# A change to a kernel

A Trainium2 kernel in raw Bass. Each change is traced through the code before it is run; then its result is given, and at the end why.

## The inputs

From the reference program:

~~~python
D_MODEL = 1024
BATCH = 1
SEQ = 512
DEPTH = 1
EPS = 1e-6
MLA_HEADS = 8
QK_NOPE = 64
QK_ROPE = 32
QK_HEAD = QK_NOPE + QK_ROPE
V_HEAD = 64
Q_LORA = 256
KV_LORA = 128
ROPE_THETA = 10000.0
Q_BLOCK = 128
RWKV_HEADS = 8
RWKV_HEAD = 64
RWKV_DIM = RWKV_HEADS * RWKV_HEAD
DECAY_LORA = 64
AAA_LORA = 64
GATE_LORA = 128
GN_EPS = 64e-5
PEER_HEADS = 8
N_KEYS = 128
N_EXPERTS = N_KEYS * N_KEYS
D_KEY = 256
HALF_KEY = D_KEY // 2
TOPK_HALF = 16
TOPK = 16
PEER_BLOCK = 64
N_BRANCH = 2
MLA_IN = Q_LORA + KV_LORA + QK_ROPE
RWKV_IN = 3 * RWKV_DIM + DECAY_LORA + AAA_LORA + GATE_LORA
GATE_IN = N_BRANCH * D_MODEL
IN_DIM = MLA_IN + RWKV_IN + GATE_IN
N_MOD = 6
N_MEM = 256
BLOCK = 128
FOX_HEADS = 8
FOX_HD = 64
SWA_HEADS = 8
SWA_KV_HEADS = 2
SWA_HD = 64
WINDOW = 128
MEM_HEADS = 4
MEM_HD = 128
N_BRANCH_2 = 3
N_EXPERTS_2 = N_KEYS * N_KEYS
PEER_QD = 256
PEER_TOPK = 16
PEER_CHUNK = 128
NEG_INF = -1e30
FOX_W = FOX_HEADS * FOX_HD
SWA_W = SWA_HEADS * SWA_HD
def setup_inputs(seed=0):
    out = dict(first_inputs(seed))
    for name, value in second_inputs(seed + 1).items():
        if name != "x":
            out[name + "_2"] = value
    return out
def setup_inputs(seed=0):
    import zlib
    import numpy as np
    out = dict(_drawn_inputs(seed))
    spreads = {}
    factors = {'norm_mix': 4.233,
     'q_a_norm': 8.0,
     'w_uq': 3.4,
     'kv_a_norm': 8.0,
     'q_norm': 8.0,
     'k_norm': 8.0,
     'w_decay_up': 25.36,
     'w_aaa_up': 3.107,
     'aaa_base': 5.052,
     'k_k': 63.072,
     'k_a': 6.852,
     'r_k': 3.221,
     'ln_x_w': 62.384,
     'ln_x_b': 64.0,
     'norm_ffn': 33.328,
     'norm1_g_2': 6.217,
     'b_gate_2': 64.0,
     'fox_q_g_2': 35.367,
     'fox_k_g_2': 34.523,
     'swa_q_g_2': 31.282,
     'swa_k_g_2': 30.807,
     'swa_sinks_2': 40.504,
     'mem_norm_g_2': 8.0,
     'mem_q_g_2': 21.927,
     'mem_k_g_2': 25.319,
     'norm2_g_2': 64.0,
     'decay_base': 3.85,
     'w_query': 2.755,
     'sub_keys1': 2.858,
     'sub_keys2': 2.8,
     'expert_down': 3.497,
     'expert_up': 2.895}
    for name, (base, spread) in spreads.items():
        noise = np.random.default_rng([zlib.crc32(name.encode()), seed]).standard_normal(out[name].shape)
        drawn = base * np.exp(spread * noise) if base else spread * noise
        out[name] = jnp.asarray(drawn.astype(out[name].dtype))
    for name, factor in factors.items():
        out[name] = (out[name] * factor).astype(out[name].dtype)
    return out
~~~

## The kernel

This version passes the check below. Parts that the changes do not touch are left out, as marked.

~~~python
import numpy as np
import concourse.bass as bass
from concourse import mybir
from contextlib import ExitStack
F32 = mybir.dt.float32
F32R = mybir.dt.float32r
U32 = mybir.dt.uint32
I32 = mybir.dt.int32
ALU = mybir.AluOpType
ACT = mybir.ActivationFunctionType
AX = mybir.AxisListType.X
ds = bass.ds
P = 128
S = 512
D = 1024
TT = S // P
DC = D // P
# ... lines 18 to 20 left out
MH, NOPE, ROPE, VH = 8, 64, 32, 64
# ... lines 22 to 26 left out
FH, FD = 8, 64
SH, SG, SD = 8, 2, 64
GH, GD = 4, 128
NMEM = 256
Y_FQ, Y_FK, Y_FV, Y_SQ, Y_SKV, Y_MQ, Y_FF, Y_GATE, Y_N = 0, 4, 8, 12, 16, 18, 22, 23, 47
# ... lines 32 to 36 left out
        self.eng, self.sem, self.n = eng, sem, 0
# ... lines 38 to 51 left out
class Room:
    def __init__(self, nc, stack, name):
        self.nc, self.stack, self.name, self.sems = nc, stack, name, []
        stack.callback(lambda: [nc.gpsimd.sem_clear(s) for s in self.sems])
    def sb(self, name, shape, dt=F32):
        return self.stack.enter_context(self.nc.sbuf_tensor(f"{self.name}_{name}", shape, dt))
    def ps(self, name, shape=(P, 512), dt=F32):
        return self.stack.enter_context(self.nc.psum_tensor(f"{self.name}_{name}", list(shape), dt))
    def sem(self, *names):
        got = [self.stack.enter_context(self.nc.semaphore(f"{self.name}_{n}")) for n in names]
        self.sems += got
        return got[0] if len(got) == 1 else got
# ... lines 64 to 72 left out
def load_stage(nc, name, pairs):
    with ExitStack() as stack:
        r = Room(nc, stack, name)
        loaded = r.sem("loaded")
        with nc.Block() as block:
            @block.sync
            def _(sp):
                for dst, src in pairs:
                    sp.dma_start(dst, src).then_inc(loaded, 16)
                sp.wait_ge(loaded, 16 * len(pairs))
# ... lines 83 to 138 left out
class FirstTile:
    def __init__(self, r):
        self.tile, self.landed, self.count = r.sb("first_tile", [P, DC, P]), r.sem("first_landed"), 0
    def fetch(self, sp, w_dram):
        sp.dma_start(self.tile[:], w_dram[0]).then_inc(self.landed, 16)
        self.count += 1
# ... lines 145 to 253 left out
        self.gather, self.first, self.count = gather, first, last - first
# ... lines 255 to 277 left out
class AdaBeside:
    def __init__(self, r, k, w_ada, bcol, mod, first, sc):
        self.k, self.w_ada, self.bcol, self.mod, self.first, self.sc = k, w_ada, bcol, mod, first, sc
# ... lines 281 to 286 left out
    def load(self, sp, i, h):
        sp.wait_ge(self.used, 2 * i + h + 1)
        src = self.w_ada[self.first:, :, h * DC // 2:(h + 1) * DC // 2]
        sp.dma_start(self.w[h][:], src[ds(i, 1)].rearrange("a p c n -> (a p) c n")).then_inc(self.w_ready[h], 16)
# ... lines 291 to 310 left out
        at = slice(4 * self.first, 4 * (self.first + self.groups))
        dve.wait_ge(self.product_ready, self.groups + 1)
        dve.tensor_tensor(self.mod[:, at], self.ps[:, 0:4 * self.groups], self.bcol[:, at], ALU.add)
def norm_stage(nc, name, k, src, chunks, width, gain, dst, shift=None, tokens=S, beats=None, fetch=None):
    beats = (beats or Beats()).over(2)
    with ExitStack() as stack:
# ... lines 317 to 320 left out
        with nc.Block(no_gpsimd_drain=True) as block:
# ... lines 322 to 329 left out
            def _(act):
                for c in range(chunks):
                    act.activation(sq[:, c, :], src[:, c, :], ACT.Square).then_inc(sq_ready, 1)
# ... lines 333 to 358 left out
def project_stage(nc, name, k, w_dram, act_in, kc, chunks, dst, tokens=S, add=None, ada=None, beats=None):
    hosting = beats is not None
    beats = (beats or Beats()).over(chunks)
    with ExitStack() as stack:
# ... lines 363 to 378 left out
        with nc.Block() as block:
# ... lines 380 to 383 left out
            def _(sp):
                def body(n, q, i):
                    sp.wait_ge(split, n + 1)
                    src = w_dram[n] if isinstance(n, int) else w_dram[ds(n, 1)].rearrange("a p c e -> (a p) c e")
                    sp.dma_start(raw[q % 2][:], src).then_inc(w_ready[q % 2], 16)
# ... lines 389 to 459 left out
def project_beside_stage(nc, name, w_dram, act_in, kc, chunks, dst, tokens, beats, first, add=None):
    beats = beats.over(chunks)
# ... lines 462 to 507 left out
def latent_norms_stage(nc, k, jobs, loads, landed):
    with ExitStack() as stack:
# ... lines 510 to 514 left out
        with nc.Block() as block:
            @block.sync
            def _(sp):
                for dst, src in loads:
                    sp.dma_start(dst, src).then_inc(landed, 16)
            @block.scalar
            def _(act):
                at = 0
                for src, _, _ in jobs:
                    for c in range(src.shape[1]):
                        act.activation(sq[:, at, :], src[:, c, :], ACT.Square).then_inc(sq_ready, 1)
# ... lines 526 to 530 left out
            def _(pe):
                at = 0
                for j, (src, _, _) in enumerate(jobs):
                    n = src.shape[1]
# ... lines 535 to 540 left out
            def _(dve):
# ... lines 542 to 545 left out
                for j, (src, _, gain) in enumerate(jobs):
                    dve.wait_ge(root_ready, j + 1)
                    link(dve.reciprocal(rstd[:, j], mean[:, j]))
                    for c in range(src.shape[1]):
                        dve.scalar_tensor_tensor(src[:, c, :], src[:, c, :], gain[:, c:c + 1], rstd[:, j], ALU.mult, ALU.mult)
def mla_heads_stage(nc, k, z, g, cq, ckv, held, landed, count, qT, kT, v_tp, spare):
    with ExitStack() as stack:
        r = Room(nc, stack, "mlah")
# ... lines 554 to 560 left out
        rot = spare[:, 0:4, :].rearrange("p a (g n) -> p a g n", n=16)
        ps = [r.ps(f"ps{u}") for u in range(4)]
        pt = [r.ps(f"pt{u}") for u in range(2)]
        made, taken, sums, roots, heads, turned, turned_used, reduced, sines, chain = r.sem(
            "made", "taken", "sums", "roots", "heads", "turned", "turned_used", "reduced", "sines", "chain")
# ... lines 566 to 570 left out
        with nc.Block() as block:
            @block.tensor
            def _(pe):
                pe.wait_ge(landed, 16 * count)
                for t in range(TT):
                    tok = slice(t * P, t * P + P)
                    if t:
                        pe.wait_ge(taken, t)
# ... lines 579 to 584 left out
                pe.wait_ge(taken, TT)
                for n in range(2 * MH):
                    src, h = (q, n) if n < MH else (kk, n - MH)
                    pe.wait_ge(heads, TT if n < MH else TT + 1)
                    if n >= 2:
                        pe.wait_ge(turned_used, n - 1)
                    for t in range(TT):
                        last = pe.transpose(pt[n % 2][0:QH, t * P:(t + 1) * P], src[:, t, h, :], k.ident[:])
                    last.then_inc(turned, 1)
            @block.scalar
            def _(act):
# ... lines 596 to 599 left out
                for n in range(2 * MH):
                    dst, h = (qT, n) if n < MH else (kT, n - MH)
                    act.wait_ge(turned, n + 1)
                    act.activation(dst[:, h, :], pt[n % 2][0:QH, :], ACT.Copy).then_inc(turned_used, 1)
            @block.vector
            def _(dve):
# ... lines 606 to 620 left out
                for t in range(TT):
# ... lines 622 to 628 left out
                    link.announce(dve.tensor_copy(kr[:, t, :], pt[0][:, 0:ROPE]), taken, t + 1)
# ... lines 630 to 652 left out
                for t in range(TT):
                    x1, x2 = q[:, t, :, NOPE:NOPE + 16], q[:, t, :, NOPE + 16:QH]
                    sin, cos = bcast(trig[:, 0, t], MH, 1), bcast(trig[:, 1, t], MH, 1)
                    dve.tensor_tensor(r4[:, 0, t], x1, cos, ALU.mult)
                    dve.tensor_tensor(r4[:, 1, t], x2, sin, ALU.mult)
                    dve.tensor_tensor(r4[:, 2, t], x1, sin, ALU.mult)
                    link(dve.tensor_tensor(r4[:, 3, t], x2, cos, ALU.mult))
                    dve.tensor_tensor(x1, r4[:, 0, t], r4[:, 1, t], ALU.subtract)
                    link.announce(dve.tensor_tensor(x2, r4[:, 2, t], r4[:, 3, t], ALU.add), heads, t + 1)
                x1, x2 = kr[:, :, 0:16], kr[:, :, 16:32]
                sin, cos = trig[:, 0], trig[:, 1]
                dve.tensor_tensor(rot[:, 0, 0:TT], x1, cos, ALU.mult)
                dve.tensor_tensor(rot[:, 1, 0:TT], x2, sin, ALU.mult)
                dve.tensor_tensor(rot[:, 2, 0:TT], x1, sin, ALU.mult)
                link(dve.tensor_tensor(rot[:, 3, 0:TT], x2, cos, ALU.mult))
# ... lines 668 to 680 stand in the diff
        tiles = list(spare) + [r.sb(f"p{u}", [P, 512])[:] for u in range(5 - len(spare))]
        p, pT = tiles[0:3], tiles[3:5]
        nmax, total, inv = r.sb("nmax", [P, N]), r.sb("total", [P, N]), r.sb("inv", [P, N])
        esink = r.sb("esink", [P, N])
# ... lines 685 to 691 stand in the diff
        with nc.Block(no_gpsimd_drain=True) as block:
            @block.gpsimd
            def _(pool):
                beats.pool(pool)
            @block.sync
            def _(sp):
                for dst, src in loads:
                    sp.dma_start(dst, src).then_inc(loaded, 16)
                if fetch:
# ... lines 701 to 706 stand in the diff
                    sp.wait_ge(saved, 16 * len(saves))
            @block.tensor
            def _(pe):
                if loads:
                    pe.wait_ge(loaded, 16 * len(loads))
                def score(n):
# ... lines 713 to 718 stand in the diff
                        last = pe.matmul(out, more[0], more[1], start=False, stop=True)
                    last.then_inc(scored, 1)
                def turn(n):
                    pe.wait_ge(weighed, n + 1)
                    if n >= 2:
                        pe.wait_ge(copied, n - 1)
                    for j in range(width[n] // P):
# ... lines 726 to 737 stand in the diff
                    if step < N:
                        score(step)
                    if 2 <= step < N + 2:
                        turn(step - 2)
                    if 3 <= step < N + 3:
                        weigh_values(step - 3)
                    beats.pe(pe, step)
            @block.scalar
            def _(act):
                if loads:
                    act.wait_ge(loaded, 16 * len(loads))
                for step in range(N + 4):
                    if step < N:
                        n = step
                        act.wait_ge(maxed, n + 1)
                        if n >= 3:
# ... lines 754 to 760 stand in the diff
                            act.activation(esink[:, n:n + 1], sinks[:, h:h + 1], ACT.Exp,
                                           bias=nmax[:, n:n + 1]).then_inc(sunk, 1)
                    if 2 <= step < N + 2:
                        n = step - 2
                        act.wait_ge(turned, n + 1)
                        if n >= 2:
                            act.wait_ge(summed, n - 1)
                        act.activation(pT[n % 2][:, 0:width[n]], pt[n % 2][:, 0:width[n]], ACT.Copy).then_inc(copied, 1)
                    beats.act(act, step)
            @block.vector
            def _(dve):
                link = Chain(dve, chain)
                masked = [0]
                if loads:
                    dve.wait_ge(loaded, 16 * len(loads))
                def peak(n):
                    bias, w, h = items[n][2], width[n], items[n][4]
                    if n == sunk_from:
                        dve.wait_ge(sinks_loaded, 16 * len(sunk_loads))
                    dve.wait_ge(scored, n + 1)
                    if bias is not None:
                        part = ps[n % SC][:, w - bias.shape[-1]:w]
# ... lines 783 to 803 stand in the diff
                    if 1 <= step <= N:
                        weigh(step - 1)
                    if 4 <= step:
                        take(step - 4)
                    beats.dve(dve, step)
def rwkv_prepare_stage(nc, k, z, g, cols, hT, KR, rk, sgate, mid_e, end_e):
    with ExitStack() as stack:
        r = Room(nc, stack, "rprep")
        d = r.sb("d", [P, 14, S])
        kk, kh, b = d[:, 0:4, :], d[:, 4:8, :], d[:, 8:12, :]
        ld, a, c, eprev = [r.sb(n, [P, RP, S]) for n in ("ld", "a", "c", "eprev")]
        einc, eneg = hT[:, 0:4, :], hT[:, 4:8, :]
# ... lines 816 to 818 left out
        loaded, shifted, squashed, products, gated, used, squares, norms, roots, cums, exps, chain = r.sem(
            "loaded", "shifted", "squashed", "products", "gated", "used", "squares", "norms", "roots", "cums", "exps", "chain")
        with nc.Block() as block:
            @block.sync
            def _(sp):
                sp.dma_start(lora[0:64, :], g["w_decay_up"]).then_inc(loaded, 16)
                sp.dma_start(lora[64:128, :], g["w_aaa_up"]).then_inc(loaded, 16)
            @block.tensor
            def _(pe):
                pe.wait_ge(loaded, 32)
# ... lines 829 to 838 left out
            def _(act):
# ... lines 840 to 842 left out
                for m in range(8):
                    act.wait_ge(products, m + 1)
                    dst, base = (ld, cols("decay_base")) if m < 4 else (a, cols("aaa_base"))
                    act.activation(dst[:, m % 4, :], ps[m][:], ACT.Sigmoid, bias=base[:, m % 4:m % 4 + 1]).then_inc(gated, 1)
# ... lines 847 to 903 left out
def rwkv_turn_stage(nc, k, z, g, KR, rk, kkT, bT, kdT, vT, bonus):
    with ExitStack() as stack:
        r = Room(nc, stack, "rturn")
# ... lines 907 to 909 left out
        loaded, turned, copied, summed = r.sem("loaded", "turned", "copied", "summed")
        kz, rr, vz = z[:, Z_K:Z_V, :], z[:, Z_R:Z_K, :], z[:, Z_V:Z_WA, :]
        units = [(src, dst, m) for src, dst in ((vz, vT), (rr, bT), (None, kkT), (kz, kdT)) for m in range(RP)]
        with nc.Block() as block:
            @block.sync
            def _(sp):
                sp.dma_start(sel[:], g["pair_sel"]).then_inc(loaded, 16)
            @block.tensor
            def _(pe):
                for n, (src, _, m) in enumerate(units):
                    if n >= 4:
                        pe.wait_ge(copied, n - 3)
                    for t in range(TT):
                        data = KR[:, m, t, 0, :] if src is None else src[:, m, t * P:(t + 1) * P]
                        last = pe.transpose(pt[n % 4][:, t * P:(t + 1) * P], data, k.ident[:])
                    last.then_inc(turned, 1)
                pe.wait_ge(loaded, 16)
# ... lines 927 to 931 left out
            def _(dve):
                for n, (_, dst, m) in enumerate(units):
                    dve.wait_ge(turned, max(n + 1, RP + 1 if n >= 3 * RP else 0))
                    dve.tensor_copy(dst[:, m, :, :], pt[n % 4][:].rearrange("p (t n) -> p t n", n=P)).then_inc(copied, 1)
                dve.wait_ge(summed, 1)
                dve.tensor_copy(bonus[:], pb[:, 0:TT * RH].rearrange("p (t h) -> p t h", h=RH))
def rwkv_solve_stage(nc, k, g, KR, Bd, Kd, kkT, bT, kdT, vT, mid_e, end_e, y):
    with ExitStack() as stack:
        r = Room(nc, stack, "rsolve")
# ... lines 941 to 946 left out
        bank = [r.ps(f"bank{u}") for u in range(8)]
        loaded, made, taken, ready = r.sem("loaded", "made", "taken", "ready")
        STEPS = 27
        N, NT, X, X1, WU, RtT, PTI, Z = Md, MdT, Moff, Md, MdT, Pa, Pb, Pd
# ... lines 951 to 983 left out
        with nc.Block() as block:
            @block.sync
            def _(sp):
                sp.dma_start(masks[:], g["masks"].rearrange("m p n -> p m n")).then_inc(loaded, 16)
                sp.dma_start(id64[:], g["id64"]).then_inc(loaded, 16)
            @block.tensor
            def _(pe):
                pe.wait_ge(ready, 1)
                n = 0
                for c in range(TT):
                    for step in range(STEPS):
                        if step in ALTERNATE:
                            needed = n - 6 if step in FROM_INPUTS else n - 2 * (step > 23)
                            if needed > 0:
                                pe.wait_ge(taken, needed)
# ... lines 999 to 1009 left out
                        for hf in range(2):
                            pe.wait_ge(taken, n - 1)
# ... lines 1012 to 1016 left out
            def _(dve):
                dve.wait_ge(loaded, 32)
# ... lines 1019 to 1026 left out
                for c in range(TT):
                    for step in range(STEPS):
                        for hf in range(2):
# ... lines 1030 to 1048 left out
                            elif step in (5, 6, 8, 9, 11, 13, 15, 16, 18, 21):
                                dst = {5: Pa, 6: Pb, 8: Pc, 9: Pd, 11: Pa, 13: N, 15: Pa, 16: Pb, 18: Pc, 21: X1}[step]
# ... lines 1051 to 1068 left out
                            ins.then_inc(taken, 1)
                            n += 1
def rwkv_finish_stage(nc, k, g, y, v_tp, bonus, sgate, oT, bufs):
    with ExitStack() as stack:
# ... lines 1073 to 1077 left out
        loaded, gates, vars_, roots, rows, turned, chain = r.sem("loaded", "gates", "vars", "roots", "rows", "turned", "chain")
        with nc.Block() as block:
            @block.sync
            def _(sp):
                sp.dma_start(lnw[:], g["ln_x_w"].to_broadcast([P, S])).then_inc(loaded, 16)
                sp.dma_start(lnb[:], g["ln_x_b"].to_broadcast([P, S])).then_inc(loaded, 16)
                sp.dma_start(wg[:], g["w_gate_up"]).then_inc(loaded, 16)
            @block.tensor
            def _(pe):
                pe.wait_ge(loaded, 48)
# ... lines 1088 to 1102 left out
            def _(dve):
# ... lines 1104 to 1114 left out
                dve.wait_ge(loaded, 48)
# ... lines 1116 to 1128 left out
def merge_stage(nc, name, z, gate0, branches, out, kc=4, bias=None, tokens=S, beats=None, fetch=None):
    nb = len(branches)
    beats = (beats or Beats()).over(nb * DC)
    with ExitStack() as stack:
# ... lines 1133 to 1136 left out
        made, taken, squashed, chain = r.sem("made", "taken", "squashed", "chain")
        w_ready = [[r.sem(f"w_ready{i}_{u}") for u in range(2)] for i in range(nb)]
        with nc.Block(no_gpsimd_drain=True) as block:
# ... lines 1140 to 1161 left out
            def _(pe):
                for m in range(DC):
                    for i, (_, o) in enumerate(branches):
                        pe.wait_ge(w_ready[i][m % 2], 16 * (m // 2 + 1))
                        n = nb * m + i
                        if n >= 5:
                            pe.wait_ge(taken, n - 4)
# ... lines 1169 to 1173 left out
            def _(dve):
                link = Chain(dve, chain)
                for m in range(DC):
                    for i in range(nb):
# ... lines 1178 to 1180 left out
                        dve.tensor_tensor(part[:, i, :], ps[n % 5][:, 0:tokens], z[:, gate0 + i * DC + m, :], ALU.mult).then_inc(taken, 1)
                        if i == nb - 1:
                            dve.wait_ge(taken, n + 1)
# ... lines 1184 to 1192 left out
class Choice:
    def __init__(self, r, g, gather, qT, keys_in, keys_of):
# ... lines 1195 to 1206 left out
        self.loaded, self.scored, self.scores_read, self.centred, self.exped, self.chain = r.sem(
            "keys_loaded", "scored", "scores_read", "centred", "exped", "choice_chain")
    def load(self, sp):
        sp.dma_start(self.keys[:], self.keys_in).then_inc(self.loaded, 16)
        sp.dma_start(self.iota[:], self.g["iota16"].to_broadcast([P, K16])).then_inc(self.loaded, 16)
    def scores(self, pe, j, at, i):
        n = LISTED * j + i
        if n == 0:
            pe.wait_ge(self.loaded, 32)
# ... lines 1216 to 1236 left out
    def piece(self, dve, link, j, t, i):
# ... lines 1238 to 1240 left out
        if i < LISTED:
            n = LISTED * j + i
            if n == 0:
                dve.wait_ge(self.loaded, 32)
# ... lines 1245 to 1289 left out
def choose_stage(nc, name, k, g, gather, qT, keys_in, keys_of, tiles, beats, saves):
    beats = beats.over(PIECES * len(tiles))
    with ExitStack() as stack:
        r = Room(nc, stack, name)
        choice = Choice(r, g, gather, qT, keys_in, keys_of)
        saved = r.sem("saved")
        with nc.Block(no_gpsimd_drain=True) as block:
# ... lines 1297 to 1300 left out
            def _(sp):
                choice.load(sp)
                for dst, src in saves:
                    sp.dma_start(dst, src).then_inc(saved, 16)
                sp.wait_ge(saved, 16 * len(saves))
# ... lines 1306 to 1326 left out
def query_stage(nc, name, k, g, gather, w_dram, hT, qT, tokens, keys_in, keys_of, tiles, rows, beats, later, first, load=None):
# ... lines 1328 to 1330 left out
    beats, later = beats.over(rest), later.over(max(PIECES * (len(tiles) - 1), 1))
# ... lines 1332 to 1427 left out
    beats = beats.over(1)
# ... lines 1429 to 1442 left out
def head_norm_stage(nc, name, row_pick, chunks, tokens=S, beats=None, forget=None, spare=None):
    N = len(chunks)
    beats = (beats or Beats()).over(2 * N)
    with ExitStack() as stack:
# ... lines 1447 to 1452 left out
        loaded, ones_ready, squared, summed, mean_ready, rooted, inverted, spread, done, chain = r.sem(
            "loaded", "ones_ready", "squared", "summed", "mean_ready", "rooted", "inverted", "spread", "done", "chain")
        with nc.Block(no_gpsimd_drain=True) as block:
# ... lines 1456 to 1459 left out
            def _(sp):
                sp.dma_start(pick, row_pick[0:2 * N, 0:N, :]).then_inc(loaded, 16)
# ... lines 1462 to 1477 left out
            def _(pe):
                pe.wait_ge(ones_ready, 1)
                for n, (_, _, width, _, _) in enumerate(chunks):
                    pe.wait_ge(squared, n + 1)
                    pe.matmul(mean[0:2 * N, 0:tokens], ones[width][:, 2 * (N - n):2 * (2 * N - n)], sq[n % 2][:],
                              start=n == 0, stop=n == N - 1).then_inc(summed, 1)
                    beats.pe(pe, n)
                pe.wait_ge(loaded, 16)
# ... lines 1486 to 1492 left out
            def _(dve):
# ... lines 1494 to 1507 left out
                for n in range(N):
# ... lines 1509 to 1511 left out
                dve.wait_ge(summed, N)
                dve.tensor_scalar(rstd[:], mean[0:2 * N, 0:tokens], EPS, None, ALU.add).then_inc(mean_ready, 1)
                dve.wait_ge(rooted, 1)
                dve.reciprocal(rstd[:], rstd[:]).then_inc(inverted, 1)
                for n in range(N):
                    chunk, dst = chunks[n][0], chunks[n][4]
                    dve.wait_ge(spread, n + 1)
                    dve.scalar_tensor_tensor(dst, chunk, gains[:, n:n + 1], ps[n % 4][:, 0:tokens], ALU.mult, ALU.mult).then_inc(done, 1)
                    beats.dve(dve, N + n)
def turn_stage(nc, name, k, units, beats=None):
    beats = (beats or Beats()).over(len(units))
    with ExitStack() as stack:
        r = Room(nc, stack, name)
        pt = [r.ps(f"pt{u}") for u in range(4)]
        turned, copied = r.sem("turned", "copied")
        with nc.Block(no_gpsimd_drain=True) as block:
# ... lines 1528 to 1535 left out
            def _(pe):
                for n, (srcs, _) in enumerate(units):
                    if n >= 4:
                        pe.wait_ge(copied, n - 3)
                    for j, src in enumerate(srcs):
                        last = pe.transpose(pt[n % 4][:, j * P:(j + 1) * P], src, k.ident[:])
# ... lines 1542 to 1544 left out
            def _(dve):
                for n, (srcs, dst) in enumerate(units):
                    dve.wait_ge(turned, n + 1)
                    dve.tensor_copy(dst, pt[n % 4][:, 0:len(srcs) * P].rearrange("p (t n) -> p t n", n=P)).then_inc(copied, 1)
                    beats.dve(dve, n)
class Forget:
# ... lines 1551 to 1563 left out
    def dve_first(self, dve):
        self.link = link = Chain(dve, self.chain)
        dve.memset(self.ones[:], 1.0)
        link.announce(dve.tensor_scalar(self.v[:], self.z[0:FH, Y_FF, :], self.bias, None, ALU.add), self.raised, 1)
# ... lines 1568 to 1586 left out
HALF = S // 2
HTILES = TT // 2
def tiles_of(chunk):
    return [chunk[:, t * P:(t + 1) * P] for t in range(chunk.shape[-1] // P)]
def memory_halves(hT):
    return hT[:, :, 0:NMEM], hT[:, :, NMEM:2 * NMEM]
def memory_stages(nc, k, ins, cols, hT, mv, beats, first_tile):
    mT, mkv = memory_halves(hT)
    norm_stage(nc, "mn", k, mT, DC, D, cols("mem_norm_g_2"), mT, tokens=NMEM, beats=beats["mn"],
               fetch=lambda sp: first_tile.fetch(sp, ins["w_mem_kv"]))
    project_beside_stage(nc, "mp", ins["w_mem_kv"], mT, DC, DC, mkv, NMEM, beats["mp"], first_tile)
    head_norm_stage(nc, "mh", ins["row_pick"], [(mkv[:, i, :], cols("mem_k_g"), GD, 1.0, mkv[:, i, :]) for i in range(4)],
                    tokens=NMEM, beats=beats["mh"])
    turn_stage(nc, "mt", k, [(tiles_of(mkv[:, 4 + i, :]), mv[:, i]) for i in range(4)], beats=beats["mt"])
# ... lines 1601 to 1606 left out
def second_mixer(nc, k, ins, cols, past, xT, hT, room, memory, half, beats, first_tile):
    own = lambda stage: f"{stage}h{half}"
    now = slice(half * HALF, (half + 1) * HALF)
    other = slice((1 - half) * HALF, (2 - half) * HALF)
    first = half * HTILES
    here = lambda t: slice((t - first) * P, (t - first + 1) * P)
    x, h = xT[:, :, now], hT[:, :, now]
    norm_stage(nc, own("n3"), k, x, DC, D, cols("norm1_g_2"), h, tokens=HALF, beats=beats["n3"],
               fetch=lambda sp: first_tile.fetch(sp, ins["w_in_2"]))
    z, gates = room[:, 0:Y_GATE, :], room[:, 0:3 * DC, :]
    foxT, swaT, memT = hT[:, 0:4, other], hT[:, 4:8, other], room[:, 3 * DC:3 * DC + 4, :]
    project_beside_stage(nc, own("p2"), ins["w_in_2"], h, DC, Y_GATE, z, HALF, beats["p2"], first_tile)
    with ExitStack() as parts:
        a = Room(nc, parts, own("parts"))
        fox_k, swa_k, v = a.sb("fox_k", [P, 4, now.stop]), a.sb("swa_k", [P, now.stop]), a.sb("v", [P, 5, now.stop // P, P])
        heads = [(z[:, Y_FQ + i, :], cols("fox_q_g"), FD, FD ** -0.5, z[:, Y_FQ + i, :]) for i in range(4)]
        heads += [(z[:, Y_FK + i, :], cols("fox_k_g"), FD, 1.0, fox_k[:, i, now]) for i in range(4)]
        heads += [(z[:, Y_SQ + i, :], cols("swa_q_g"), SD, SD ** -0.5, z[:, Y_SQ + i, :]) for i in range(4)]
        heads += [(z[:, Y_SKV, :], cols("swa_k_g"), SD, 1.0, swa_k[:, now])]
        heads += [(z[:, Y_MQ + i, :], cols("mem_q_g"), GD, GD ** -0.5, z[:, Y_MQ + i, :]) for i in range(4)]
        fq, fk = a.sb("fq", [66, FH // 2, HALF]), a.sb("fk", [66, FH // 2, now.stop])
        with ExitStack() as rates:
            forget = Forget(Room(nc, rates, own("forget")), z, cols("b_forget")[0:FH], fq[:], fk[:], past.low, past.last_sum, now)
            head_norm_stage(nc, own("hn"), ins["row_pick"], heads, tokens=HALF, beats=beats["hn"], forget=forget,
                            spare=room[:, Y_GATE:, :].rearrange("p a n -> p (a n)"))
        tiles = range(first, first + HTILES)
        turn_stage(nc, own("vt"), k, [(tiles_of(z[:, Y_FV + i, :]), v[:, i, first:first + HTILES]) for i in range(4)]
                   + [(tiles_of(z[:, Y_SKV + 1, :]), v[:, 4, first:first + HTILES])], beats=beats["vt"])
        with ExitStack() as fox:
            a = Room(nc, fox, own("fox"))
            lanes = lambda head: slice(head % 2 * 64, head % 2 * 64 + 2)
            items = []
            for c in range(FH // 2):
                for t, head in [(t, 2 * c + o) for t in tiles for o in range(2)]:
                    part = slice(head % 2 * FD, head % 2 * FD + FD)
                    items.append((z[part, Y_FQ + c, here(t)], fox_k[part, c, 0:(t + 1) * P], k.causal[:],
                                  [v[:, c, j, part] for j in range(t + 1)], head, t - first,
                                  (fq[lanes(head), c, here(t)], fk[lanes(head), c, 0:(t + 1) * P])))
            kept = [(fox_k[:, :, 0:HALF], past.fox_k), (swa_k[:, 0:HALF], past.swa_k), (v[:, :, 0:HTILES, :], past.v)]
            alibi, sinks = a.sb("alibi", [P, SH, 2 * P]), a.sb("sinks", [P, SH])
            sunk_from = len(items)
            for pair in range(SH // 2):
                for t, head in [(t, 2 * pair + o) for t in tiles for o in range(2)]:
                    grp = head // (SH // SG)
                    part = slice(grp * SD, grp * SD + SD)
# ... lines 1652 to 1668 stand in the diff
                fetch=lambda sp: first_tile.fetch(sp, ins["w_out_2"]))
# ... lines 1670 to 1676 stand in the diff
    room = r.sb("room", [P, 2 * PH * S // HALF, HALF])
    memory = nc.dram_tensor("memory_scratch", [P, 8, NMEM], F32, kind="Internal").ap()
    half_done = HTILES * NJ + UP_AT + 6
    first_layer_done = TT * NJ + UP_AT + 6
    keys_of_first = lambda c: c % 2
    keys_of_second = lambda c: c
    at = lambda t: (t, t % TT * P)
    qT = room[:].rearrange("p (c u) n -> p c (u n)", u=S // HALF)
    gather = Gather(r, k, xT, layers)
    beats = shared_out(gather, 0, half_done, {"choose1": 62, "mn": 8, "mp": 50, "mh": 12, "mt": 4, "choose": 144})
    query_stage(nc, "c0", k, ins, gather, ins["w_query"], hT, qT, S, ins["keys1"], keys_of_first, [at(0), at(1)], [at(t) for t in range(TT)],
                Beats(), beats["choose1"], first_tile, load=(memory_halves(hT)[0], ins["memT"].rearrange("(c p) t -> p c t", p=P)))
    with ExitStack() as stack:
        mv, mkv = Room(nc, stack, "mem").sb("mv", [P, 4, 2, P]), memory_halves(hT)[1]
        memory_stages(nc, k, ins, cols, hT, mv, beats, first_tile)
        choose_stage(nc, "c23", k, ins, gather, qT, ins["keys1"], keys_of_first, [at(2), at(3)], beats["choose"],
                     [(memory[:, 0:4, :], mkv[:, 0:4, :]), (memory[:, 4:8, :], mv[:].rearrange("p h j n -> p h (j n)"))])
# ... lines 1694 to 1696 left out
    for half in range(2):
        t = TT + HTILES * half
        beats = shared_out(gather, starts[half], ends[half], MIXER_LENGTHS)
        second_mixer(nc, k, ins, cols, past, xT, hT, room, memory, half, beats, first_tile)
        h, qT = hT[:, :, half * HALF:(half + 1) * HALF], room[:, 0:2 * PH, :]
        later = Beats(gather, ends[half], starts[1] if half == 0 else ends[1] + 48)
        query_stage(nc, f"c{t}", k, ins, gather, ins["w_peer_q"], h, qT, HALF, ins["keys2"], keys_of_second, [(t, 0), (t + 1, P)], [(t, 0), (t + 1, P)],
                    beats["choose"], later, first_tile)
# ... lines 1705 to 1709 left out
def build(nc, ins, where, out):
    with ExitStack() as whole:
        r = Room(nc, whole, "held")
# ... lines 1713 to 1725 left out
        with ExitStack() as mixer:
            m = Room(nc, mixer, "mix")
# ... lines 1728 to 1730 left out
            oT = m.sb("oT", [P, 4, S])
            with ExitStack() as mla:
                a = Room(nc, mla, "mla")
                qT, kT, v_tp = a.sb("qT", [QH, MH, S]), a.sb("kT", [QH, MH, S]), a.sb("v", [P, TT, MH, VH])
                with ExitStack() as heads:
                    b = Room(nc, heads, "latent")
# ... lines 1737 to 1739 left out
                    loads = [(held[0][:], ins["w_uq"].rearrange("(c p) n -> p c n", p=P)), (held[1][:], ins["w_ukv"]),
# ... lines 1741 to 1743 left out
                    latent_norms_stage(nc, k, [(latents[0], 256, cols("q_a_norm")), (latents[1], 128, cols("kv_a_norm"))], loads, landed)
                    mla_heads_stage(nc, k, z, ins, *latents, held, landed, len(loads), qT, kT, v_tp, hT)
                items = [(qT[:, h, t * P:(t + 1) * P], kT[:, h, 0:(t + 1) * P], k.causal[:],
                          [v_tp[:, j, h, :] for j in range(t + 1)], h, t, None) for h in range(MH) for t in range(TT)]
                attention_stage(nc, "mlaa", k, items, MH, VH, oT)
            with ExitStack() as rwkv:
                a = Room(nc, rwkv, "rwkv")
# ... lines 1751 to 1754 left out
                with ExitStack() as early:
                    rk = Room(nc, early, "early").sb("rk", [P, RP, S])
# ... lines 1757 to 1763 left out
                merge_stage(nc, "mg1", z, Z_GATE, [(ins["w_o_mla"], oT), (ins["w_o_rwkv"], yT)], hT)
            project_stage(nc, "po1", k, ins["w_out"], hT, DC, DC, xT, add=(mod[:, 2 * DC:3 * DC], xT))
        gain_stage(nc, "g2", gain, cols("norm_ffn"), mod[:, 4 * DC:5 * DC])
        first_tile = FirstTile(r)
        norm_stage(nc, "n2", k, xT, DC, D, gain, hT, shift=mod[:, 3 * DC:4 * DC], fetch=lambda sp: first_tile.fetch(sp, ins["w_query"]))
        experts_and_second_mixer(nc, r, k, ins, cols, xT, hT, mod, first_tile)
        with ExitStack() as stack:
            stored = Room(nc, stack, "end").sem("stored")
# ... lines 1772 to 1776 left out
def gain_stage(nc, name, gain, g, scale):
    with ExitStack() as stack:
        r = Room(nc, stack, name)
# ... lines 1780 to 1791 left out
def _layout(inp):
    f = {n: np.asarray(v) for n, v in inp.items()}
    first = lambda n: f[n][0]
# ... lines 1795 to 1818 left out
    w = first("w_in_2")
    sq = w[:, 1544:2056].reshape(D, 2, 4, SD).transpose(0, 2, 1, 3).reshape(D, 512)
    a["w_in_2"] = np.concatenate([w[:, 0:1536], sq, w[:, 2056:2312], w[:, 2312:2824], w[:, 1536:1544], zeros(D, 120), w[:, 2824:]], axis=1)
# ... lines 1822 to 1849 left out
    at, parts, where = 0, [], {}
# ... lines 1851 to 1862 left out
    ins = {n: nc.dram_tensor(f"in_{n}", list(v.shape), mybir.dt.from_np(v.dtype), kind="ExternalInput").ap()
           for n, v in arrays.items()}
# ... lines 1865 to 1868 left out
~~~

## The check

Each version is built for the chip and then run in the instruction-level simulator with its race detector on. The run must end, and the outputs must be finite and agree with the reference within bounds. A version can fail by a data race, a semaphore race, a deadlock, NaN or inf, wrong values, a read of memory that it has not written, or a refusal by the build. The simulator fills memory that was never written with NaN and refuses most reads of bytes that still belong to an earlier tile. The race detector takes semaphore waits and drains, with what follows from them, as order. Queue order serves between TensorE's matmuls and transposes, except in the row-tile case below; on another engine it does not order a compute instruction's write after an earlier compute instruction's read, whatever the distance. It also counts as data races, when nothing orders them, two engines on one PSUM bank and 32-partition quadrant, reads included; two matmuls from different row tiles of one tiling mode into one bank and quadrant; and two Pool instructions in which different Q7 cores both read or both write the same 16 partitions, the cores being counted from each operand's start partition. A wait on an engine's compute instruction covers its earlier compute instructions. Most reads of SBUF or PSUM bytes last written under another tensor's name are refused, padding included.

## Change 1, to the kernel above

~~~diff
--- before.py
+++ after.py
@@ -668,13 +668,20 @@
                 dve.tensor_tensor(x1, rot[:, 0, 0:TT], rot[:, 1, 0:TT], ALU.subtract)
                 link(dve.tensor_tensor(x2, rot[:, 2, 0:TT], rot[:, 3, 0:TT], ALU.add))
                 dve.tensor_copy(kk[:, :, :, NOPE:QH], bcast(kr[:], MH, 2)).then_inc(heads, 1)
-def attention_stage(nc, name, k, items, heads, vdim, oT, sunk_from=None, sinks=None, sunk_T=None, sunk_loads=(), loads=(), saves=(), beats=None, spare=(), fetch=None):
-    per = P // vdim
+def attention_stage(nc, name, k, items, heads, vdim, oT, sunk_from=None, sinks=None, sunk_T=None, sunk_loads=(), loads=(), saves=(), beats=None, spare=(), fetch=None,
+                    sunk_to=None, whole_T=None, late_loads=()):
     N = len(items)
     sunk_from = N if sunk_from is None else sunk_from
+    sunk_to = N if sunk_to is None else sunk_to
+    sunken = lambda n: sunk_from <= n < sunk_to
     hosting = beats is not None
     SC, PO = (2, 1) if hosting else (3, 2)
-    apart = PO == 2 or all(items[n][4] % per != items[n + 1][4] % per for n in range(N - 1))
+    def lands(n):
+        if n >= sunk_to:
+            return 0, P, whole_T, items[n][4]
+        per = P // vdim
+        return items[n][4] % per * vdim, vdim, sunk_T if n >= sunk_from else oT, items[n][4] // per
+    column = lambda n: (n // PO % 2) * P
     beats = (beats or Beats()).over(N + 4)
     with ExitStack() as stack:
         r = Room(nc, stack, name)
@@ -685,7 +692,7 @@
         ps = [r.ps(f"ps{u}") for u in range(SC)]
         pt = [r.ps(f"pt{u}") for u in range(2)]
         po = [r.ps(f"po{u}") for u in range(PO)]
-        loaded, saved, sinks_loaded = r.sem("loaded", "saved", "sinks_loaded")
+        loaded, saved, sinks_loaded, late = r.sem("loaded", "saved", "sinks_loaded", "late")
         scored, biased, maxed, exped, sunk, weighed, turned, copied, summed, taken, chain = r.sem(
             "scored", "biased", "maxed", "exped", "sunk", "weighed", "turned", "copied", "summed", "taken", "chain")
         width = [it[1].shape[-1] for it in items]
@@ -701,6 +708,8 @@
                     fetch(sp)
                 for dst, src in sunk_loads:
                     sp.dma_start(dst, src).then_inc(sinks_loaded, 16)
+                for dst, src in late_loads:
+                    sp.dma_start(dst, src).then_inc(late, 16)
                 for dst, src in saves:
                     sp.dma_start(dst, src).then_inc(saved, 16)
                 if saves:
@@ -713,6 +722,8 @@
                     q_ap, k_ap, more = items[n][0], items[n][1], items[n][6]
                     if n >= SC:
                         pe.wait_ge(exped, n - SC + 1)
+                    if n == sunk_to:
+                        pe.wait_ge(late, 16 * len(late_loads))
                     out = ps[n % SC][:, 0:width[n]]
                     last = pe.matmul(out, q_ap, k_ap, start=True, stop=more is None)
                     if more is not None:
@@ -726,12 +737,12 @@
                         last = pe.transpose(pt[n % 2][:, j * P:(j + 1) * P], p[n % 3][:, j * P:(j + 1) * P], k.ident[:])
                     last.then_inc(turned, 1)
                 def weigh_values(n):
-                    vs, at = items[n][3], (items[n][4] % per) * vdim
+                    vs, (at, size, _, _), c = items[n][3], lands(n), column(n)
                     pe.wait_ge(copied, n + 1)
-                    if n >= 2 or n and not apart:
-                        pe.wait_ge(taken, n - 1 if apart else n)
+                    if n >= 2:
+                        pe.wait_ge(taken, n - 1)
                     for j, v in enumerate(vs):
-                        last = pe.matmul(po[n % PO][at:at + vdim, 0:P], v, pT[n % 2][:, j * P:(j + 1) * P],
+                        last = pe.matmul(po[n % PO][at:at + size, c:c + P], v, pT[n % 2][:, j * P:(j + 1) * P],
                                          start=j == 0, stop=j == len(vs) - 1)
                     last.then_inc(summed, 1)
                 for step in range(N + 4):
@@ -754,7 +765,7 @@
                             act.wait_ge(turned, n - 2)
                         act.activation(p[n % 3][:, 0:width[n]], ps[n % SC][:, 0:width[n]], ACT.Exp, bias=nmax[:, n:n + 1],
                                        accum_out=total[:, n:n + 1]).then_inc(exped, 1)
-                        if n >= sunk_from:
+                        if sunken(n):
                             h = items[n][4]
                             if n == sunk_from:
                                 act.wait_ge(sinks_loaded, 16 * len(sunk_loads))
@@ -783,21 +794,20 @@
                         masked[0] += 1
                         link.announce(dve.tensor_tensor(part, part, bias, ALU.add), biased, masked[0])
                     link(dve.reduce_max(nmax[:, n:n + 1], ps[n % SC][:, 0:w], AX))
-                    if n >= sunk_from:
+                    if sunken(n):
                         link(dve.tensor_tensor(nmax[:, n:n + 1], nmax[:, n:n + 1], sinks[:, h:h + 1], ALU.max))
                     dve.tensor_scalar(nmax[:, n:n + 1], nmax[:, n:n + 1], -1.0, None, ALU.mult).then_inc(maxed, 1)
                 def weigh(n):
                     dve.wait_ge(exped, n + 1)
-                    if n >= sunk_from:
+                    if sunken(n):
                         dve.wait_ge(sunk, n - sunk_from + 1)
                         link(dve.tensor_tensor(total[:, n:n + 1], total[:, n:n + 1], esink[:, n:n + 1], ALU.add))
                     link(dve.reciprocal(inv[:, n:n + 1], total[:, n:n + 1]))
                     dve.tensor_scalar(p[n % 3][:, 0:width[n]], p[n % 3][:, 0:width[n]], inv[:, n:n + 1], None, ALU.mult).then_inc(weighed, 1)
                 def take(n):
-                    h, t = items[n][4], items[n][5]
-                    at = (h % per) * vdim
+                    t, (at, size, dst, h), c = items[n][5], lands(n), column(n)
                     dve.wait_ge(summed, n + 1)
-                    dve.tensor_copy((sunk_T if n >= sunk_from else oT)[at:at + vdim, h // per, t * P:(t + 1) * P], po[n % PO][at:at + vdim, 0:P]).then_inc(taken, 1)
+                    dve.tensor_copy(dst[at:at + size, h, t * P:(t + 1) * P], po[n % PO][at:at + size, c:c + P]).then_inc(taken, 1)
                 for step in range(N + 4):
                     if step < N:
                         peak(step)
@@ -1652,17 +1662,16 @@
                     k0 = max(t - 1, 0)
                     items.append((z[part, Y_SQ + head % 4, here(t)], swa_k[part, k0 * P:(t + 1) * P],
                                   alibi[:, head, (0 if t else P):2 * P], [v[:, 4, j, part] for j in range(k0, t + 1)], head, t - first, None))
-            spare = [room[:, Y_GATE + 2 * u:Y_GATE + 2 * u + 2, :].rearrange("p a n -> p (a n)") for u in range(4)]
+            sunk_to = len(items)
+            mkv = z[:, Y_FK:Y_SQ, :]
+            items += [(z[:, Y_MQ + head, here(t)], mkv[:, head, :], None, [mkv[:, 4 + head, j * P:(j + 1) * P] for j in range(2)], head, t - first, None)
+                      for head in range(GH) for t in tiles]
+            spare = [room[:, c:c + 2, :].rearrange("p a n -> p (a n)") for c in (Y_SKV, Y_FF, 3 * DC + 4, 3 * DC + 6)]
             attention_stage(nc, own("foxa"), k, items, FH, FD, foxT, sunk_from=sunk_from, sinks=sinks, sunk_T=swaT, beats=beats["attention"], spare=spare,
+                            sunk_to=sunk_to, whole_T=memT, late_loads=[(mkv, memory)],
+                            fetch=lambda sp: first_tile.fetch(sp, ins["w_in_2"][Y_GATE:Y_N]),
                             sunk_loads=[(alibi[:], ins["alibi"]), (sinks[:], ins["swa_sinks"].to_broadcast([P, SH]))],
                             loads=kept if half else [], saves=[] if half else [(there, here_) for here_, there in kept])
-        with ExitStack() as mem:
-            mkv = Room(nc, mem, own("mem")).sb("mkv", [P, 8, NMEM])
-            items = [(z[:, Y_MQ + head, here(t)], mkv[:, head, :], None, [mkv[:, 4 + head, j * P:(j + 1) * P] for j in range(2)], head, t - first, None)
-                     for head in range(GH) for t in tiles]
-            attention_stage(nc, own("mema"), k, items, GH, GD, memT, loads=[(mkv[:], memory)], beats=beats["mema"],
-                            spare=[room[:, c, :] for c in [Y_GATE] + list(range(3 * DC + 4, 4 * DC))],
-                            fetch=lambda sp: first_tile.fetch(sp, ins["w_in_2"][Y_GATE:Y_N]))
     project_beside_stage(nc, own("pg"), ins["w_in_2"][Y_GATE:Y_N], h, DC, 3 * DC, gates, HALF, beats["pg"], first_tile)
     merge_stage(nc, own("mg2"), gates, 0, [(ins["w_fox_o"], foxT), (ins["w_swa_o"], swaT), (ins["w_mem_o"], memT)], h,
                 bias=cols("b_gate_2"), tokens=HALF, beats=beats["mg"],
@@ -1670,7 +1679,7 @@
     project_beside_stage(nc, own("po2"), ins["w_out_2"], h, DC, DC, x, HALF, beats["po"], first_tile, add=(k.ones, x))
     norm_stage(nc, own("n4"), k, x, DC, D, cols("norm2_g_2"), h, tokens=HALF, beats=beats["n4"],
                fetch=lambda sp: first_tile.fetch(sp, ins["w_peer_q"]))
-MIXER_LENGTHS = {"n3": 2, "p2": 40, "hn": 15, "vt": 0, "attention": 48, "mema": 4, "pg": 42, "mg": 21, "po": 12, "n4": 2,
+MIXER_LENGTHS = {"n3": 2, "p2": 40, "hn": 15, "vt": 0, "attention": 52, "pg": 42, "mg": 21, "po": 12, "n4": 2,
                  "choose": 67}
 def experts_and_second_mixer(nc, r, k, ins, cols, xT, hT, mod, first_tile):
     layers = [(ins["experts1"], ACT.Gelu_apprx_tanh, mod[:, 5 * DC:6 * DC]), (ins["experts2"], ACT.Gelu, None)]
~~~

### Trace

1. The hunks in order.
- Signature: adds `sunk_to`, `whole_T`, `late_loads`. `apart` goes, and `lands(n)` and `column(n)` come in, giving start partition, size, destination, destination column and the 128-column half of a `po` bank.
- A semaphore `late` is added to the stage.
- SP: the late DMAs are queued after `sunk_loads` and before `saves`.
- `score`: PE waits on `late` at `n == sunk_to`.
- `weigh_values`: the wait becomes `taken >= n - 1` for every n >= 2, and the output is `po[n % PO][at:at + size, c:c + P]`.
- ACT and DVE: `n >= sunk_from` becomes `sunken(n)`; `take` reads the new place.
- `second_mixer`: the memory items join the fox/swa list, `mkv` moves into `z[:, Y_FK:Y_SQ, :]`, the spares move, the fetch moves, and the `mema` stage goes.
- `MIXER_LENGTHS`: attention goes from 48 to 52 and `mema` 4 is dropped; the sum is unchanged.

2. Item numbers for a half. Fox: 4 pairs x 2 tiles x 2 heads = 16, n = 0..15. Swa: another 16, n = 16..31. Memory: 4 heads x 2 tiles = 8, n = 32..39. So `sunk_from` = 16, `sunk_to` = 32, N = 40. `beats` is passed, so `hosting` is true, SC = 2 and PO = 1.

3. Is `mkv` free storage? Chunks 4..11 of `z`, 256 columns each, and NMEM = 256, so the shape [128, 8, 256] matches `memory`. `heads` has normalised the FK chunks into `fox_k`, and `vt` has turned FV into `v`. The attention items read `z` only at Y_FQ (0..3), Y_SQ (12..15) and Y_MQ (18..21). Both earlier readers sit in earlier Blocks. The bytes are dead and keep the name of `room`.

4. Does every reader of `mkv` follow the load? Only PE reads it: `k_ap` in `score` and `v` in `weigh_values`. `score(32)` runs at step 32 behind `pe.wait_ge(late, 16 * len(late_loads))`, that is 16 from one DMA. `weigh_values(32)` is at step 35, later on the same engine. The Trainium skill's DMA page makes the full count of 16 the sign that the data has landed, so this is ordered. `late` has one waiter and one DMA, so the count is not ambiguous.

5. Do the spares collide? `c in (Y_SKV, Y_FF, 28, 30)` gives chunks 16-17, 22-23, 28-29, 30-31. `memT` is 24..27 and MQ is 18..21. SKV was copied to `swa_k` and `v[:, 4]`; FF was read by `Forget`, whose scope has ended. No overlap. The old spares 23..30 would have hit `memT`, now written in the same stage. Four spares make 3 `p` and 1 `pT`, and one `sb` makes the fifth, as before.

6. Sinks. `sunken(32)` is false, so `sunk` reaches 16, from n = 16..31, and `weigh(31)` waits for 31 - 16 + 1 = 16. Memory items skip it in both engines. `esink` and `sinks` are not indexed for them. `bias` is None for memory, so `masked` does not advance. These agree.

7. Fetch. The order of fetches stays n3, gates, merge's, n4, and `p2`, the consumer of the previous tile, ended earlier. The fetched tile is used in `pg`. SP queues it before `sunk_loads`, with no wait, so it cannot block.

8. `mlaa` call: no beats, so PO = 2, SC = 3, `sunk_to` = `sunk_from` = N; `lands` yields `oT` and the old partitions. `column(n)` = (n // 2 % 2) * 128, inside a 512-column bank. The wait is `n - 1` from n = 2, as it was with `apart` true. Item n and item n - 1 are in different banks. Nothing changed in order.

9. Now the `po` bank for PO = 1. There is one bank, `po[0]`. `column(n)` = n % 2 * 128. Which of PE's writes and DVE's reads may coincide? `weigh_values(n)` waits `taken >= n - 1`, so takes 0..n-2 are finished; `take(n - 1)` may still be running.
- Fox, n = 5: head parity alternates (`2 * c + o`), so item 4 lands on partitions 0..63 and item 5 on 64..127. Different quadrants of the bank; harmless.
- Swa, n = 17: head parity alternates likewise, 0..63 and 64..127. Item 16 follows item 15 (head 7, upper half) with head 0, lower half. Harmless.
- Memory, n = 33: `lands` returns `0, P, whole_T, head` for both 32 and 33. PE writes partitions 0..127, columns 128..255 of `po[0]`, while DVE in `take(32)` reads partitions 0..127, columns 0..127 of the same `po[0]`.
Different columns, same bank, all four quadrants shared.

10. Does the boundary add a case? Item 31 is head 7, partitions 64..127, column 128. `weigh_values(32)` writes 0..127, column 0, after `taken >= 31`, that is after `take(30)`. `take(31)` reads quadrants 2 and 3 of the bank being written. So the first exposed pair is already n = 32.

11. Could another chain order `take(31)` before `weigh_values(32)`? On PE at step 35, before that call:
- `score(35)` waits `exped >= 34`, which needs peak(33), DVE step 33.
- `turn(33)` waits `weighed >= 34`, which is `weigh(33)` at DVE step 34.
- `weigh_values(32)` waits `copied >= 33`, which follows `turned`, and ACT's `summed >= 31`.
DVE's step order is peak, weigh, take; `take(30)` is in step 34 after `weigh(33)`, and `take(31)` is in step 35, after `peak(35)` and `weigh(34)`. None of the PE waits reaches step 35 of DVE. `take(31)` waits only `summed >= 32`, which is met as soon as `weigh_values(31)` ends. The two are unordered. At n = 33..36 the same arithmetic holds one step later each; at n = 37..39 `score` has ended, and at n = 39 `turn` too, so there are fewer waits and the pairs are unordered likewise.
The removed clause `n and not apart` gave `taken >= n` for exactly this case: the old memory stage had `per` = 1, `apart` false.
The bodies of `beats.pe` and `beats.dve` are left out; no printed line there orders `taken`.

12. Would the numbers be spoilt by accumulation too? Each group on PE ends before the next starts, and `start=True` clears bits, not data, so item n - 1's columns keep their values. The column split protects the bytes only. The Trainium skill's PSUM page says a PE write and a VectorE read in one bank and quadrant collide even at disjoint columns, so guarding must go by bank x quadrant.

13. Weighing. Storage, late load, sinks and fetch close. The single fault is `weigh_values(n)` for n = 32..39 against `take(n - 1)` in `po[0]`, with no wait between them. No cycle appears, since the waits only became weaker. The forecast is a PSUM bank conflict reported as a data race, in the first half's attention stage.

Verdict before the run: it fails with a data race (chance of passing: 4 in 100).

### Result

The version failed with a data race.

~~~text
PsumBankConflict: PSUM bank conflict (core 0): DVE READ(foxah0_po0) and the earlier PE WRITE(foxah0_po0) both use PSUM bank 7, partitions 64-95, and nothing orders them: the earlier instruction is PE instruction #4665 and engine DVE is only synchronized with PE instructions through #4661.
Prior Instruction I-13717 :  PE Matmult out=[dt.float32@foxah0_po0_set:[[512, 128], [1, 128]]] in=[dt.float32@held_room_set+7808:[[8192, 128], [1, 128]], dt.float32@held_room_set+2176:[[8192, 128], [1, 128]]] start_tensor_calc=False stop_tensor_calc=True tile_size=(128, 128) tile_position=(0, 0)  update:S[foxah0_summed]++1
Current Instruction I-14897 : DVE TensorCopy wait:S[foxah0_summed]>=32 out=[dt.float32@held_hT_set+266112:[[4096, 64], [1, 128]]] in=[dt.float32@foxah0_po0_set+32896:[[512, 64], [1, 128]]]  update:S[foxah0_taken]++1
~~~

## Trying a fix

Steps 9 to 11 found this. PE #4665 is the last matmul of `weigh_values(32)`, on 128 partitions; the DVE read at 32896 = 64 * 512 + 128 is `take(31)`. Items from `sunk_to` need `taken >= n` when PO is 1; item 32 needs it too.

~~~diff
--- before.py
+++ after.py
@@ -741,5 +741,5 @@
                     pe.wait_ge(copied, n + 1)
                     if n >= 2:
-                        pe.wait_ge(taken, n - 1)
+                        pe.wait_ge(taken, n if PO == 1 and n >= sunk_to else n - 1)
                     for j, v in enumerate(vs):
                         last = pe.matmul(po[n % PO][at:at + size, c:c + P], v, pT[n % 2][:, j * P:(j + 1) * P],
~~~

For n = 32..39, `take(n - 1)` now finishes before PE writes the bank; fox and swa pairs stay apart by quadrant, and `mlaa` keeps its wait. `take(n - 1)` stands in DVE step n + 3 behind `scored >= n + 4`, which PE signals earlier in its own step, so no cycle appears. A second fault in the moved `mkv`, the spares or the left-out beats could still show, but the printed code supports their order. Chance of passing: 88 in 100.

The patched version passed the check.

The run confirms the order on `po[0]`; the patched version was not run on a chip. It cures the fault without needless order, giving up the overlap of `take(n - 1)` with `weigh_values(n)` for n = 32..39. The forecast's `scored >= n + 4` holds only up to n = 36: no `peak` runs from step 40. Its "the printed code supports their order" guesses at the beats, whose bodies are left out.

## Why change 1 failed

The deciding rule is in the message and in the Trainium skill's PSUM page: bank and quadrant count, not columns. Before the change the memory items waited for the previous take, and the end of the fox and swa stage's Block kept their reads from the first memory write. That page says colliding reads mostly return wrong data and the run ends with status 1004, so on a chip the output would be at risk whenever the two overlap (not run).

The trace in hindsight. The forecast was right. Steps 9 to 11 decided it: step 10 names the very pair reported, and step 11 recounts the waits correctly.

Two slips. Step 1 has "the 128-column half of a `po` bank". A bank holds 512 fp32 columns, so 128 is a quarter, as step 8 implies with "a 512-column bank". Step 13 has "the waits only became weaker", but `pe.wait_ge(late, 16 * len(late_loads))` is new. It closes no cycle, because SP queues that DMA without waiting for PE.

Step 11 leaves `beats.pe` and `beats.dve` open because their bodies are left out. The message settles that they do not order the reported pair. The patched version supports the closings on `mkv`, the spares, the sinks and the fetch. The trace named no second fault, and none showed.

To carry over. When stages that share a PSUM bank are merged, recheck by bank and quadrant every pair of accesses from two engines that no wait orders, the pair at the seam included. Moving outputs to other columns of the bank does not replace the wait on an earlier read of the same quadrants.
